# A change to a kernel

A Trainium2 kernel in Tile. Each change is traced through the code before it is run; then its result is given, and at the end why.

## The inputs

From the reference program:

~~~python
D_MODEL = 1024
BATCH = 1
SEQ = 256
DEPTH = 1
CHUNK = 64
N_MEM = 256
N_BRANCH = 4
MIX_W = D_MODEL // 2
CONV_WIDTH = 31
GLA_H = 4
GLA_DK = MIX_W // (2 * GLA_H)
GLA_DV = MIX_W // GLA_H
GLA_LOWRANK = 16
GLA_TAU = 16.0
SB_DH = 64
SB_H = MIX_W // SB_DH
SB_BLOCK = 128
LRU_BLOCKS = 8
LRU_BW = MIX_W // LRU_BLOCKS
LRU_CONV = 4
LRU_C = 8.0
MEM_H = 4
MEM_DH = D_MODEL // MEM_H
N_EXPERTS = 32
TOP_K = 4
MOE_FF = D_MODEL
SWIGLU_LIMIT = 7.0
SWIGLU_ALPHA = 1.702
MOE_BLOCK = 128
LN_EPS = 1e-5
DEEPNORM_ALPHA = (2 * DEPTH) ** 0.25
DEEPNORM_BETA = (8 * DEPTH) ** -0.25
IN_SIZES = (MIX_W, MIX_W,
            GLA_H * GLA_DK, GLA_H * GLA_DK, GLA_H * GLA_DV, GLA_H * GLA_DV, GLA_LOWRANK,
            SB_H * SB_DH, SB_H * SB_DH, SB_H * SB_DH,
            MIX_W, MIX_W,
            N_BRANCH * D_MODEL)
IN_COLS = sum(IN_SIZES)
SPLIT_POINTS = tuple(int(v) for v in np.cumsum(IN_SIZES)[:-1])
kernel_name = "hybrid_streaming_encoder_deepnorm_moe"
~~~

The reference program's inputs, by name, type and shape:

~~~text
x: float32 [1, 256, 1024]
mem: float32 [1, 256, 1024]
ln0_g: float32 [1024]
ln0_b: float32 [1024]
w_in: float32 [1, 1024, 9232]
b_in: float32 [1, 9232]
conv_a_w: float32 [1, 31, 512]
conv_a_b: float32 [1, 512]
ln_a_g: float32 [1, 512]
ln_a_b: float32 [1, 512]
gla_wa2: float32 [1, 16, 256]
gla_ba: float32 [1, 256]
gla_norm_g: float32 [1, 128]
conv_d_w: float32 [1, 4, 512]
conv_d_b: float32 [1, 512]
lru_wa: float32 [1, 8, 64, 64]
lru_ba: float32 [1, 512]
lru_wx: float32 [1, 8, 64, 64]
lru_bx: float32 [1, 512]
lru_lambda: float32 [1, 512]
w_branch: float32 [1, 4, 512, 1024]
w_out: float32 [1, 1024, 1024]
b_out: float32 [1, 1024]
ln1_g: float32 [1, 1024]
ln1_b: float32 [1, 1024]
ca_wq: float32 [1, 1024, 1024]
ca_wk: float32 [1, 1024, 1024]
ca_wv: float32 [1, 1024, 1024]
ca_wo: float32 [1, 1024, 1024]
ln2_g: float32 [1, 1024]
ln2_b: float32 [1, 1024]
router_w: float32 [1, 1024, 32]
router_b: float32 [1, 32]
moe_w1: float32 [1, 32, 1024, 2048]
moe_b1: float32 [1, 32, 2048]
moe_w2: float32 [1, 32, 1024, 1024]
moe_b2: float32 [1, 32, 1024]
ln3_g: float32 [1, 1024]
ln3_b: float32 [1, 1024]
~~~

## The kernel

This version passes the check below. Parts that the changes do not touch are left out, as marked.

~~~python
from contextlib import ExitStack
import concourse.bass as bass
import concourse.tile as tile
from concourse import mybir
from concourse._compat import with_exitstack
F32 = mybir.dt.float32
F32R = mybir.dt.float32r
BF16 = mybir.dt.bfloat16
I32 = mybir.dt.int32
AF = mybir.ActivationFunctionType
ALU = mybir.AluOpType
AX = mybir.AxisListType
ET = mybir.EngineType
PSUM = bass.MemoryType.PSUM
P = 128
D = 1024
T = 256
# ... lines 18 to 28 stand in the diff
GATE_ALPHA = 1.702
LIMIT = 7.0
NEG = -1.0e30
BIG = 1024.0
_COLS = {}
_n = 0
for _name, _w in (("b0", 20), ("b1", 52), ("blr", 1), ("ln0g", 8), ("ln0b", 8), ("caw", 124), ("cab", 4),
                  ("lnag", 4), ("lnab", 4), ("gba", 2), ("gng", 1), ("cdw", 16), ("cdb", 4), ("lba", 4),
                  ("lbx", 4), ("lam", 4), ("ln1g", 8), ("ln1b", 8), ("ln2g", 8), ("ln2b", 8)):
    _COLS[_name] = _n
    _n += _w
NCOL = _n
@with_exitstack
def hybrid_layer_kernel(ctx: ExitStack, tc: tile.TileContext, t, dbg=None):
    nc = tc.nc
    V, A, G, PE, S = nc.vector, nc.scalar, nc.gpsimd, nc.tensor, nc.sync
    ctx.enter_context(tc.manual_schedule())
    def dump(name, ap):
        if dbg and name in dbg:
            S.dma_start(dbg[name], ap)
    xrow = t["x"].rearrange("b (n p) d -> p (b n) d", p=P)
    cp = ctx.enter_context(tc.tile_pool(name="consts", bufs=1))
    slots = {}
    def open_ring(names, **kw):
        pool = ctx.enter_context(tc.tile_pool(name="ring_" + names[0], bufs=1, reuse_waits="tile", **kw))
        slots.update((n, pool) for n in names)
    def slot(where, shape, name, dt=F32):
        return slots[where].tile(shape, dt, tag=where, name=name)
    open_ring(["m", "raw0", "raw1", "hi0", "hi1", "hi2", "lo0", "lo1", "lo2"])
    pre = ctx.enter_context(ExitStack())
    pmm = pre.enter_context(tc.tile_pool(name="pmm", bufs=2, space=PSUM, reuse_waits="tile"))
    pax = pre.enter_context(tc.tile_pool(name="pax", bufs=2, space=PSUM, reuse_waits="tile"))
    pzs = ExitStack()
    pz = pzs.enter_context(tc.tile_pool(name="pz", bufs=4, space=PSUM, side="right", reuse_waits="tile"))
# ... lines 63 to 69 left out
    cols = cp.tile([P, NCOL], F32, name="cols")
    def col(name, j=0, rows=P):
        o = _COLS[name] + j
        return cols[:rows, o:o + 1]
    def bias_col(c):
        return col("b0", c // P) if c < 2560 else col("b1", (c - 2576) // P)
    ident = cp.tile([P, P], F32, name="ident")
    G.memset(ident, 0.0)
    G.affine_select(out=ident, in_=ident, compare_op=ALU.not_equal, fill=1.0, base=0, pattern=[[-1, P]],
                    channel_multiplier=1)
    eps = cp.tile([P, 1], F32, name="eps")
    G.memset(eps, EPS)
    def aggr(pool, st, tag):
        mv = pool.tile([P, 2], F32, tag=tag + "mv", name=tag + "mv", bufs=2)
        V.bn_aggr(mv, st)
        rstd = pool.tile([P, 1], F32, tag=tag + "rs", name=tag + "rs", bufs=2)
        A.activation(rstd, mv[:, 1:2], AF.Sqrt, bias=eps)
        return mv[:, 0:1], rstd
    def norm(x, mean, rstd):
        V.reciprocal(rstd, rstd)
        V.tensor_scalar(x, x, mean, rstd, ALU.subtract, ALU.mult)
# ... lines 91 to 93 left out
    def mm3(out, wa, xa, ks, first=True, last=True):
# ... lines 95 to 101 left out
    class Unit:
# ... lines 103 to 105 left out
        def load(self):
            where = "m" if self.i == 2 else f"raw{(self.i - (self.i > 2)) % 2}"
# ... lines 108 to 125 left out
    chains, conv, heavy = [], [None], []
# ... lines 127 to 146 left out
    def step(n=1):
        for _ in range(n):
            i = st_["done"]
            prime(i + 3, i + 2)
            advance()
            prime(i + 4, i + 3)
            r = queue[i].run(queue[i].w)
            next(r)
            advance()
            for _ in r:
                pass
            st_["done"] += 1
    def cm(ps, j, w, x, k, off=0):
# ... lines 160 to 167 left out
    def psum():
        pool, tag = pms[pmi[0] % len(pms)]
        pmi[0] += 1
        return pool.tile([P, 2, T], F32, tag=tag, name="ps_mm")
    def to_cm(xn, n, dst, g, b, alloc=None):
        for q in range(2):
            ps = alloc() if alloc else pax.tile([P, 4, P], F32, tag="ax", name="ps_tr")
            for j in range(4):
                k = 4 * q + j
                PE.transpose(ps[:, j, :], xn[:, k * P:(k + 1) * P], ident)
            for j in range(4):
                k = 4 * q + j
                o = dst[:, k, n * P:(n + 1) * P]
                if q:
                    V.tensor_scalar(o, ps[:, j, :], col(g, k), col(b, k), ALU.mult, ALU.add)
                else:
                    A.activation(o, ps[:, j, :], AF.Identity, bias=col(b, k), scale=col(g, k))
# ... lines 185 to 205 left out
    def eva_g(q):
        def f(ps):
            sg = ttile(ap, 512, "a_sg").rearrange("p (b t) -> p b t", b=2)
# ... lines 209 to 213 left out
    def ttile(pool, n, tag, bufs=None, dt=F32):
# ... lines 215 to 239 left out
    to_cm(xt[1], 1, hTf, "ln0g", "ln0b", lambda: pz.tile([P, 4, P], F32, tag="z", name="ps_tr"))
# ... lines 241 to 253 left out
    G.affine_select(out=ntri, in_=nones, compare_op=ALU.is_ge, fill=0.0, base=0, pattern=[[-1, P]],
                    channel_multiplier=1)
# ... lines 256 to 259 left out
    for j in (0, 2):
        G.affine_select(out=zmask[:, j, :], in_=zmask[:, j, :], compare_op=ALU.is_gt, fill=NEG, base=0,
                        pattern=[[1, P]], channel_multiplier=-1)
    cmaskf = bp.tile([P, P], F32, name="cmaskf")
    G.memset(cmaskf, 1.0)
    G.affine_select(out=cmaskf, in_=cmaskf, compare_op=ALU.is_ge, fill=0.0, base=0, pattern=[[1, P]],
                    channel_multiplier=-1)
# ... lines 267 to 308 left out
        ps_m = pax.tile([P, T], F32, tag="ax", name="ps_am")
# ... lines 310 to 315 left out
        ps_m = pax.tile([P, T], F32, tag="ax", name="ps_av")
# ... lines 317 to 334 left out
    tcp = xc_.enter_context(tc.tile_pool(name="br_c", bufs=1, reuse_waits="tile"))
# ... lines 336 to 392 left out
                ps = pax.tile([P, T], F32, tag="ax", name="ps_yc")
# ... lines 394 to 402 left out
    tb = xs.enter_context(tc.tile_pool(name="br_b", bufs=1, side="right", reuse_waits="tile"))
    b16, e1, e2, e3 = (ttile(tb, 512, n) for n in ("b16", "e1", "e2", "e3"))
# ... lines 405 to 413 left out
        ps_l = pax.tile([16, T], F32, tag="ax", name="ps_lr")
# ... lines 415 to 419 left out
        ps_x = pax.tile([P, 2, T], F32, tag="ax", name="ps_ga")
# ... lines 421 to 426 left out
        A.activation(e2, e2, AF.Exp, scale=-1.0)
        A.activation(e2, e2, AF.Ln, bias=1.0)
# ... lines 429 to 432 left out
        b3 = b16.rearrange("p (c s) -> p c s", s=64)
        V.tensor_tensor(e3.rearrange("p (c s) -> p c s", s=64), b3[:, :, 63:64].to_broadcast([P, 8, 64]), b3, ALU.subtract)
        A.activation(e1, b16, AF.Exp, scale=1.0 / 16.0)
        A.activation(e2, b16, AF.Exp, scale=-1.0 / 16.0)
        A.activation(e3, e3, AF.Exp, scale=1.0 / 16.0)
# ... lines 438 to 460 left out
    def chain_b():
# ... lines 462 to 466 left out
            ps = pax.tile([P, 4, P], F32, tag="ax", name="ps_st")
# ... lines 468 to 478 left out
        ps = pax.tile([P, 4, P], F32, tag="ax", name="ps_ke")
# ... lines 480 to 488 left out
            ps = pax.tile([P, 2, P], F32, tag="ax", name="ps_kv")
# ... lines 490 to 501 left out
        for n in range(NT):
            for par in range(2):
                hr = slice(par * 64, par * 64 + 64)
                ps = pax.tile([P, 2, P], F32, tag="ax", name="ps_o")
                for j in range(2):
                    h = 2 * j + par
                    PE.matmul(ps[:, j, :], st[:, n, h, :], vb[:, n, h * P:(h + 1) * P], start=True, stop=False,
                              skip_group_check=True)
# ... lines 510 to 545 left out
    td = xs.enter_context(tc.tile_pool(name="br_d", bufs=1, side="right", reuse_waits="tile"))
# ... lines 547 to 563 left out
    def chain_d():
# ... lines 565 to 574 left out
        A.activation(l_e, l_e, AF.Exp, scale=-1.0)
# ... lines 576 to 591 left out
        t2 = xd2.enter_context(tc.tile_pool(name="br_d2", bufs=1, reuse_waits="tile"))
        dr, di, th = (b4(ttile(t2, 4 * T, n)) for n in ("d_r", "d_i", "d_th"))
        ri = (dr, di)
        for m in range(2):
            for q in range(2):
                ps = psum()
                for j in range(2):
                    c = 2 * q + j
                    for par in range(2):
                        rows = slice(par * 64, (par + 1) * 64)
                        PE.matmul(ps[rows, j, :], lru[rows, m, c, :], xc[rows, c, :], start=True, stop=True,
                                  skip_group_check=True)
# ... lines 604 to 619 left out
        A.activation(th, th, AF.Sqrt, scale=-1.0)
# ... lines 621 to 645 left out
            g = ap.tile([P, 2, T], F32, tag="gate", name="gate", bufs=4)
# ... lines 647 to 715 left out
    pm4 = pm4s.enter_context(tc.tile_pool(name="pm4", bufs=4, space=PSUM, side="right", reuse_waits="tile"))
# ... lines 717 to 725 left out
    p3 = small.enter_context(tc.tile_pool(name="p3", bufs=1, side="right", reuse_waits="tile"))
# ... lines 727 to 781 left out
    def unit_v(q):
        def run(w):
# ... lines 784 to 788 left out
            v_done.append(q)
        queue.append(Unit(t["ca_wv"][q], KD, 256, run))
    def half(ps, n, w, ks, first, last):
        sl = slice(n * P, (n + 1) * P)
        mm3(ps, (lambda i: oT[0][:, i, sl], lambda i: oT[1][:, i, sl]),
            (lambda i: w[0][:, i, :], lambda i: w[1][:, i, :]), ks, first, last)
    def eva_o(q, n, ps):
        sl = slice(q * 256, (q + 1) * 256)
        V.scalar_tensor_tensor(h[:, n, sl], h[:, n, sl], ALPHA, ps, ALU.mult, ALU.add)
        V.bn_stats(st2[n][:, q, :], h[:, n, sl])
    def unit_o(q):
        def run(w):
            ps = [psum()[:, 0, :] for _ in range(NT)]
            if q == 0:
                half(ps[0], 0, w, range(6), True, False)
                yield
                half(ps[1], 1, w, range(6), True, False)
                for n in range(NT):
                    half(ps[n], n, w, range(6, 8), False, True)
                    eva_o(q, n, ps[n])
            elif q == 1:
                for n in range(NT):
                    half(ps[n], n, w, range(8), True, True)
                    eva_o(q, n, ps[n])
                    if n == 0:
                        yield
# ... lines 815 to 829 stand in the diff
    unit_k(0)
    for q in range(4):
        unit_out(q)
    for q in range(1, 4):
        unit_k(q)
    for q in range(4):
        unit_q(q)
# ... lines 837 to 840 left out
    chains.append(chain_a())
    chains.append(chain_mem())
    until(NMIX)
    assert not chains, chains
    dump("merged", merged)
    br.close()
    open_ring(["k", "v", "ah", "al", "e1", "e2", "b"])
    rt = ctx.enter_context(tc.tile_pool(name="routing", bufs=1, reuse_waits="tile"))
    merged_x = (slot("ah", [P, KD, T], "merged_hi", F32R), slot("al", [P, KD, T], "merged_lo", F32R))
    for q in range(4):
        sl = slice(2 * q, 2 * q + 2)
# ... lines 852 to 858 stand in the diff
    for kind in GROUPS:
        groups.append([(free_ranks[c].pop(0), c) for c in KINDS[kind]])
    assert not any(free_ranks.values()), free_ranks
# ... lines 862 to 876 stand in the diff
            e = index[r]
        return t[name][bass.ds(e, 1), rows, :].rearrange("o p c -> (o p) c")
    def load_experts(n):
        while loaded[0] < min(n, len(stream)):
            where = ring_order[loaded[0]]
            which, r, k = stream[loaded[0]]
            loaded[0] += 1
            if which == 0:
# ... lines 885 to 897 stand in the diff
    ones32 = p3.tile([P, NE], F32, name="ones32")
    iota = rt.tile([P, T + FB], F32, name="iota")
    aident = rt.tile([P, P], F32, name="aident")
# ... lines 901 to 913 stand in the diff
        G.memset(ones32, 1.0)
        G.iota(iota, pattern=[[1, T + FB]], base=-int(BIG), channel_multiplier=0, allow_small_or_imprecise_dtypes=True)
        G.memset(aident, 0.0)
        G.affine_select(out=aident, in_=aident, compare_op=ALU.not_equal, fill=ALPHA, base=0, pattern=[[-1, P]],
                        channel_multiplier=1)
        G.iota(tie[:, :NE], pattern=[[-1, NE]], base=NE - 1, channel_multiplier=0, allow_small_or_imprecise_dtypes=True)
        G.iota(tie[:, NE:], pattern=[[0, 1]], base=NE - 1, channel_multiplier=-1, allow_small_or_imprecise_dtypes=True)
        G.iota(ecol[:, 0:1], pattern=[[0, 1]], base=0, channel_multiplier=1, allow_small_or_imprecise_dtypes=True)
        for j in range(4):
# ... lines 923 to 937 stand in the diff
                sl = slice(q * D, (q + 1) * D)
                A.copy(b1s[:rows, sl], b1f[:rows, sl])
# ... lines 940 to 945 stand in the diff
    hf = slot("f", [P, KD, T], "h1T_f")
    g1, b1 = bcast("ln1_g"), bcast("ln1_b")
    def chain_ln1():
        mr = [aggr(p3, st1[n], "l1") for n in range(NT)]
        for n in range(NT):
            norm(h[:, n, :], *mr[n])
        yield
        to_cm(h[:, 0, :], 0, hf, "ln1g", "ln1b")
        yield
        to_cm(h[:, 1, :], 1, hf, "ln1g", "ln1b")
# ... lines 956 to 962 left out
    chains.append(chain_ln1())
    step(3)
    qT = slot("m", [P, KD, T], "qT")
    v_done = []
    oT = []
    def chain_att(hd):
        yield
        pr = p3.tile([P, NT, T], F32, tag="pr", name="pr", bufs=4)
        ps = pax.tile([P, NT, T], F32, tag="ax", name="ps_sc")
# ... lines 972 to 974 left out
        mx_ = p3.tile([P, NT], F32, tag="mx", name="mx", bufs=2)
        sm = p3.tile([P, NT], F32, tag="sm", name="sm", bufs=2)
        V.tensor_reduce(mx_, ps, AX.X, ALU.max, negate=True)
        for n in range(NT):
            A.activation(pr[:, n, :], ps[:, n, :], AF.Exp, bias=mx_[:, n:n + 1], accum_out=sm[:, n:n + 1])
        V.reciprocal(sm, sm)
        V.tensor_tensor(pr, pr, sm[:, :, None].to_broadcast([P, NT, T]), ALU.mult)
        while hd not in v_done:
            yield
        pt = p3.tile([P, 2, T], F32, tag="pt", name="pt", bufs=2)
        ps = pax.tile([P, 2, T], F32, tag="ax", name="ps_pt")
        for n in range(NT):
            for m in range(2):
                PE.transpose(ps[:, m, n * P:(n + 1) * P], pr[:, n, m * P:(m + 1) * P], ident)
        V.tensor_copy(pt, ps)
        yield
        if not oT:
            oT.extend([slot("ah", [P, KD, T], "oT_hi", F32R), slot("al", [P, KD, T], "oT_lo", F32R)])
        ps = pax.tile([P, 2, T], F32, tag="ax", name="ps_ov")
        for j in range(2):
            for m in range(2):
                PE.matmul(ps[:, j, :], vm[:, m, (2 * hd + j) * P:(2 * hd + j + 1) * P], pt[:, m, :], start=m == 0, stop=m == 1)
        sl = slice(2 * hd, 2 * hd + 2)
        split(ps, oT[0][:, sl, :], oT[1][:, sl, :])
    step(4)
    load_experts(3)
    step(4)
    load_experts(5)
# ... lines 1003 to 1021 stand in the diff
    kg = rt.tile([P, 2, NT, NE], F32, name="kg")
    kgT = rt.tile([P, 2 * T], F32, name="kgT")[96:]
# ... lines 1024 to 1038 stand in the diff
        V.tensor_scalar(eq, lg, thr, None, ALU.is_equal)
        V.tensor_scalar(nd, m8[:, 0:4], thr, None, ALU.is_equal)
        V.tensor_reduce(sm, nd, AX.X, ALU.add)
        yield
# ... lines 1043 to 1052 stand in the diff
            PE.matmul(ps, onesb, mskb[:, 0, :], start=True, stop=False)
        PE.matmul(ps, tri, mskb[:, n, :], start=n == 0, stop=True)
        V.scalar_tensor_tensor(key[:, n, :], m, -BIG, ps, ALU.mult, ALU.add)
    def gates_of(n, m, ex):
        s2 = r("s2", 1)
# ... lines 1058 to 1075 stand in the diff
            for cap in sorted({c for _, c in group}, reverse=True):
                rs = [r for r, c in group if c == cap]
                w = len(rs) * cap
                V.tensor_tensor(sg[:, n, c0:c0 + w].rearrange("p (e s) -> p e s", s=cap),
                                iota[:, None, :cap].to_broadcast([P, len(rs), cap]),
                                key[:, n, rs[0]:rs[-1] + 1, None].to_broadcast([P, len(rs), cap]), ALU.is_equal)
# ... lines 1082 to 1108 stand in the diff
    for n in range(NT):
# ... lines 1110 to 1124 stand in the diff
    over = p3.tile([1, NE], F32, name="over")
    novr = p3.tile([1, 1], F32, name="novr")
# ... lines 1127 to 1147 stand in the diff
                      skip_group_check=True)
    small.close()
    pre.close()
    open_ring(["n"], side="right")
    mp = ctx.enter_context(tc.tile_pool(name="moe", bufs=1, side="right", reuse_waits="tile"))
    xg = mp.tile([P, KD, P], F32, name="xg")
    ph = ctx.enter_context(tc.tile_pool(name="ph", bufs=1, space=PSUM, reuse_waits="tile"))
    py = ctx.enter_context(tc.tile_pool(name="py", bufs=2, space=PSUM, reuse_waits="tile"))
    def one_bank(shape, name):
        return py.tile(shape, F32, tag="y", name=name)
# ... lines 1158 to 1164 stand in the diff
        if cap == 64:
            return hp_[m][i * 64:i * 64 + 64, :]
        return hp_[0][(2 * m + i) * 32:(2 * m + i) * 32 + 32, :]
    def up(r, cap, x, weight, hp_=None):
        if hp_ is None:
            hp_ = [one_bank([P, 512], "ps_h") for _ in range(2)] if cap == 128 else []
            hp_ += two_banks("ps_h")
        mi = [(m, i) for m in range(2) for i in range(2)]
        for m, i in mi:
            c = (2 * m + i) * 512
            PE.matmul(up_out(cap, hp_, m, i), sel[:96, r:r + 1].to_broadcast([96, cap]), b1s[:, c:c + 512],
                      start=True, stop=False, skip_group_check=True)
        for k in range(KD):
            w = weight(k)
            for m, i in mi:
                c = (2 * m + i) * 512
                PE.matmul(up_out(cap, hp_, m, i), x[:, k, :], w[:, c:c + 512], start=False, stop=k == KD - 1,
                          skip_group_check=True)
        return hp_
    def swiglu(cap, hp_, act):
        for i in range(2 if cap == 128 else 1):
            rows = slice(0, 128 if cap > 32 else 64)
            g, sg = act[rows, i * 512:(i + 1) * 512], mp.tile([P, 512], F32, tag="sg", name="sg")[rows]
            hg, hl = hp_[2 * i][rows, :], hp_[2 * i + 1] if cap > 32 else hp_[0][64:, :]
            V.tensor_scalar(g, hg, LIMIT, None, ALU.min)
            A.activation(sg, g, AF.Sigmoid, scale=GATE_ALPHA)
            if cap > 32:
                lin = hl
            else:
                lin = mp.tile([P, 512], F32, tag="lin", name="lin")[rows]
            V.tensor_scalar(lin, hl, LIMIT, -LIMIT, ALU.min, ALU.max)
            V.scalar_tensor_tensor(g, lin, 1.0, g, ALU.add, ALU.mult)
            V.tensor_tensor(g, g, sg, ALU.mult)
    def transpose_act(cap, act, at):
        rows = 128 if cap > 32 else 64
        for i in range(2 if cap == 128 else 1):
            ps = one_bank([P, 4, rows], "ps_at")
            for j in range(4):
                PE.transpose(ps[:, j, :], act[:rows, i * 512 + j * P:i * 512 + (j + 1) * P], ident[:rows, :rows])
            if cap == 128:
                V.tensor_copy(at[:, 4 * i:4 * i + 4, :], ps)
            else:
                V.tensor_copy(at.rearrange("p (i j) s -> p j i s", i=2), ps.rearrange("p j (i s) -> p j i s", i=2))
        return at
    def at_tile(cap, tag):
        return mp.tile([P, KD * (P if tag == "at" else FB)], F32, tag=tag, name=tag)[:, :KD * cap].rearrange("p (k s) -> p k s", k=KD)
    def scatter(r, cap, off, tag):
        m = 1 if cap == 128 else 2
        sg = mp.tile([P, NT, P], F32, tag="sc", name="sc")[:, :, :m * cap]
        for n in range(NT):
            V.tensor_scalar(sg[:, n].rearrange("p (a s) -> p a s", a=m), iota[:, None, off:off + cap].to_broadcast([P, m, cap]),
                            key[:, n, r:r + 1], gate[:, n, r:r + 1], ALU.is_equal, ALU.mult)
        ps = one_bank([P, NT, P], "ps_sc")[:m * cap]
        for n in range(NT):
            PE.transpose(ps[:, n, :], sg[:, n], ident)
        o = mp.tile([P, NT, P], F32, tag=tag, name=tag)[:m * cap]
        A.copy(o, ps)
        return o
    def down(cap, at, weight, tag="y"):
        ps = [one_bank([P, 512], "ps_y") for _ in range(2 if cap == 128 else 1)]
        for k in range(KD):
            w = weight(k // 2)[:, k % 2, :]
            for q in range(2):
                if cap == 128:
                    o = ps[q]
                elif cap == 64:
                    o = ps[0][q * 64:q * 64 + 64, :]
                else:
                    o = ps[0][(2 * (k % 2) + q) * 32:(2 * (k % 2) + q) * 32 + 32, :]
                PE.matmul(o, at[:, k, :], w[:, q * 512:(q + 1) * 512], start=k < (2 if cap == 32 else 1),
                          stop=k >= KD - (2 if cap == 32 else 1), skip_group_check=True)
        y = mp.tile([P, D if tag == "y" else 512], F32, tag=tag, name=tag)
        if cap == 128:
            A.copy(y[:, :512], ps[0])
            V.tensor_copy(y[:, 512:], ps[1])
        elif cap == 64:
            A.copy(y[:, :512], ps[0])
        else:
            A.copy(y[:64, :512], ps[0][:64, :])
            V.tensor_tensor(y[:64, :512], y[:64, :512], ps[0][64:, :], ALU.add)
        return y
    def combine(cap, y, sc, last=False):
        for n in range(NT):
            for q in range(2):
                if cap == 128:
                    a, b = sc[:, n, :], y[:, q * 512:(q + 1) * 512]
                else:
                    rows = slice(q * cap, q * cap + cap)
                    a, b = sc[rows, n, :], y[rows, :512]
                PE.matmul(acc[n][q], a, b, start=False, stop=last, skip_group_check=True)
    act0 = mp.tile([P, D], F32, name="act0")
    def more_tokens():
        some = [ET.PE, ET.Activation, ET.DVE, ET.SP]
        n_over = nc.values_load(order[0:1, 2 * NE:], engines=some, min_val=0, max_val=NE)
        with tc.If(n_over > 0, preferred_fallthrough_block=False):
            for r in range(NE):
                n_r = nc.values_load(order[0:1, NE + r:NE + r + 1], engines=some, min_val=0, max_val=T)
# ... lines 1262 to 1272 stand in the diff
                        sg = mp.tile([P, NT, P], F32, tag="sc", name="sg1")
                        for n in range(NT):
                            V.tensor_tensor(sg[:, n, :FB], iota[:, off:off + FB], key[:, n, r:r + 1].to_broadcast([P, FB]),
                                            ALU.is_equal)
                        pss = two_banks("ps_g")
                        gather_mm(pss, sg, FB)
                        xo = at_tile(FB, "ao")
                        gather_out(pss, xo, FB)
                        ho = up(r, FB, xo, weight1, [one_bank([P, 512], "ps_ho") for _ in range(2)])
                        act = mp.tile([P, 512], F32, tag="yo", name="yo")
                        swiglu(FB, ho, act)
                        so = scatter(r, FB, off, "to")
                        at = transpose_act(FB, act, at_tile(FB, "ao"))
                        ws = {}
                        def weight2_once(k):
                            if k not in ws:
# ... lines 1289 to 1295 stand in the diff
        c0 = 0
        for r, c in g:
# ... lines 1298 to 1347 stand in the diff
        return slice(q * 512, (q + 1) * 512)
    def stats(n, q):
        V.bn_stats(st[n][:, q, :], acc[n][q])
        if q:
            mr.append(aggr(mp, st[n], "l3"))
    def centre(n, q):
        V.scalar_tensor_tensor(r[:, n, sl(q)], acc[n][q], mr[n][0], g3[:, sl(q)], ALU.subtract, ALU.mult)
    def scale(n, q):
        o = r[:, n, sl(q)]
        if q == 0:
            V.scalar_tensor_tensor(o, o, mr[n][1], b3_[:, sl(q)], ALU.mult, ALU.add)
        else:
            A.mul(o, o, mr[n][1])
            G.tensor_tensor(o, o, b3_[:, sl(q)], ALU.add)
    def store(n, q):
        S.dma_start(orow[:, n, sl(q)], r[:, n, sl(q)])
# ... lines 1364 to 1366 left out
    V.reciprocal(mr[0][1], mr[0][1])
    scale(0, 1)
# ... lines 1369 to 1372 left out
    V.reciprocal(mr[1][1], mr[1][1])
    scale(1, 1)
    centre(0, 0)
    scale(0, 0)
# ... lines 1377 to 1385 left out
def _layout(inputs):
# ... lines 1387 to 1394 left out
    cols = np.concatenate(
# ... lines 1396 to 1431 left out
~~~

## The check

Each version is built for the chip and then run in the instruction-level simulator with its race detector on. The run must end, and the outputs must be finite and agree with the reference within bounds. A version can fail by a data race, a semaphore race, a deadlock, NaN or inf, wrong values, a read of memory that it has not written, or a refusal by the build. The simulator fills memory that was never written with NaN and refuses most reads of bytes that still belong to an earlier tile. Tile gives a tile its slot at its first write; tiles of one tag take their slots in the order in which the code first writes them, while other ready work may be reordered; a deadlock over slots is found when the kernel is built.

## Change 1, to the kernel above

~~~diff
--- before.py
+++ after.py
@@ -18,11 +18,11 @@
 NT = 2
 KD = 8
 NE = 32
-CAPS = [128] * 5 + [64] * 11 + [32] * 16
-GROUPS = "ABBABABABABCBSB"
-KINDS = {"A": (128,), "B": (64, 32, 32), "C": (64, 64), "S": (64,)}
+AHEAD = [0, NE - 1]
+CAPS = [64] * 2 + [128] * 4 + [64] * 10 + [32] * 16
+GROUPS = "CBBABABABABCBB"
+KINDS = {"A": (128,), "B": (64, 32, 32), "C": (64, 64)}
 FB = 64
-MORE_AT = 16
 POOL_PART = 5
 EPS = 1e-5
 ALPHA = 2.0 ** 0.25
@@ -815,15 +815,30 @@
             elif q == 2:
                 w2 = (w, queue[st_["done"] + 1].w)
                 pss = (ps, [psum()[:, 0, :] for _ in range(NT)])
-                for n in range(NT):
-                    for i in range(2):
-                        half(pss[i][n], n, w2[i], range(8), True, True)
-                        eva_o(2 + i, n, pss[i][n])
-                        if n == 1 and i == 0:
-                            ln2_in(0)
-                    if n == 0:
-                        ln2_norm(0)
-                        yield
+                half(pss[0][0], 0, w2[0], range(8), True, True)
+                eva_o(2, 0, pss[0][0])
+                h_in(0, 0, 4)
+                half(pss[1][0], 0, w2[1], range(8), True, True)
+                eva_o(3, 0, pss[1][0])
+                ln2_stats(0)
+                yield
+                h_in(1, 0, 4)
+                half(pss[0][1], 1, w2[0], range(8), True, True)
+                eva_o(2, 1, pss[0][1])
+                h_in(0, 4, 8)
+                half(pss[1][1], 1, w2[1], range(4), True, False)
+                logits(0, 0, 8)
+                logits(1, 0, 4)
+                h_in(1, 4, 6)
+                half(pss[1][1], 1, w2[1], range(4, 8), False, True)
+                ln2_norm(0)
+                choice[0] = choose(0)
+                next(choice[0])
+                eva_o(3, 1, pss[1][1])
+                ln2_stats(1)
+                h_in(1, 6, 8, True)
+                logits(1, 4, 6)
+                logits(1, 6, 8)
             else:
                 yield
         queue.append(Unit(t["ca_wo"][q], KD, 256, run))
@@ -852,7 +867,8 @@
         split(merged[:, sl, :], merged_x[0][:, sl, :], merged_x[1][:, sl, :])
     kT = slot("k", [P, KD, T], "kT")
     vm = slot("v", [P, NT, D], "vm")
-    ring = ["e1", "e2", "f", "x0", "x1", "k", "m", "raw0", "raw1", "hi1", "lo1", "hi2", "lo2", "hi0", "lo0", "ah", "al", "b", "n"]
+    ring = ["e1", "e2", "f", "x0", "x1", "k", "m", "raw0", "raw1", "hi1", "lo1", "hi2", "lo2", "hi0", "lo0", "ah", "al", "v", "b",
+            "n"]
     ring_order = ring * (12 * NE // len(ring) + 2)
     free_ranks = {c: [r for r in range(NE) if CAPS[r] == c] for c in set(CAPS)}
     groups = []
@@ -862,15 +878,14 @@
     units = [u for g in groups for u in g]
     stream = []
     for i, (r, _) in enumerate(units + [(None, 0)]):
-        if r is not None:
-            stream += [(0, r, k) for k in range(KD)]
-        if i != 1:
-            stream += [(1, units[max(i - 1, 0)][0], k) for k in range(KD // 2)]
-    w1, w2, index = [[] for _ in range(NE)], [[] for _ in range(NE)], {0: 0}
+        first = [(0, r, k) for k in range(KD)] if r is not None else []
+        second = [(1, units[i - 1][0], k) for k in range(KD // 2)] if i else []
+        stream += second + [(2, None, 0)] + first if i == NE - 1 else first + second
+    w1, w2, index, gb3 = [[] for _ in range(NE)], [[] for _ in range(NE)], {}, []
     loaded = [0]
     def expert_rows(name, r, rows, e=None):
-        if r == 0:
-            return t[name][0, rows, :]
+        if r < len(AHEAD):
+            return t[name][AHEAD[r], rows, :]
         if e is None:
             if r not in index:
                 index[r] = nc.values_load(order[0:1, r:r + 1], engines=[ET.SP], min_val=0, max_val=NE - 1)
@@ -885,13 +900,20 @@
                 w = slot(where, [P, 2 * D], "w1")
                 S.dma_start(w, expert_rows("moe_w1", r, slice(k * P, (k + 1) * P)))
                 w1[r].append(w)
+            elif which == 2:
+                w = slot(where, [P, 2, D], "gb3")
+                for j in range(2):
+                    S.dma_start(w[:, j, :], t["ln3_" + "gb"[j]].rearrange("(o d) -> o d", o=1).to_broadcast([P, D]))
+                gb3.append(w)
             else:
                 w = slot(where, [P, 2, D], "w2")
                 S.dma_start(w, expert_rows("moe_w2", r, slice(k * 256, (k + 1) * 256)).rearrange("(j p) c -> p j c", p=P))
                 w2[r].append(w)
-    misc = slot("b", [P, 2 * D], "misc")
-    rw = misc[:, 0:KD * NE].rearrange("p (k e) -> p k e", k=KD)
-    rb = misc[:, KD * NE:(KD + 1) * NE]
+    rwf, rwg = (p3.tile([P, KD, NE], F32, name=n) for n in ("rw", "rwg"))
+    rb = p3.tile([P, NE], F32, name="rb")
+    rsum = p3.tile([NE, 2], F32, name="rsum")
+    rgb = p3.tile([P, 2, NE], F32, name="rgb")
+    gb2 = slot("b", [P, 2, D], "gb2")
     b1f = slot("e1", [96, 2 * D], "b1f")
     tri = p3.tile([P, P], BF16, name="tri")
     onesb = p3.tile([P, P], BF16, name="onesb")
@@ -901,13 +923,17 @@
     b12 = rt.tile([P, 2 * D], BF16, name="b12")
     b1s, b2 = b12[:96], b12[96:].bitcast(F32)
     sel = rt.tile([P, NE], BF16, name="sel")
-    self_ = p3.tile([P, NE], F32, name="selF")
+    self_ = rt.tile([P, NE], F32, name="selF")
     tie = p3.tile([P, NE + 1], F32, name="tie")
     ecol = p3.tile([P, 2], BF16, name="ecol")
     caps = p3.tile([1, NE], F32, name="caps")
     def chain_const():
-        S.dma_start(rw, t["router_w"])
+        S.dma_start(rwf, t["router_w"])
         S.dma_start(rb, t["router_b"].rearrange("(o d) -> o d", o=1).to_broadcast([P, NE]))
+        for j in range(2):
+            S.dma_start(gb2[:, j, :], t["ln2_" + "gb"[j]].rearrange("(o d) -> o d", o=1).to_broadcast([P, D]))
+        o = _COLS["ln2g"]
+        G.tensor_tensor(rwg, rwf, cols[:, o:o + KD, None].to_broadcast([P, KD, NE]), ALU.mult)
         G.memset(tri, 1.0)
         G.affine_select(out=tri, in_=tri, compare_op=ALU.is_gt, fill=0.0, base=0, pattern=[[1, P]], channel_multiplier=-1)
         G.memset(onesb, 1.0)
@@ -923,15 +949,25 @@
             rows = slice(32 * j, 32 * j + 32)
             if j:
                 G.tensor_scalar(tie[rows, NE:], tie[rows, NE:], float(32 * j), None, ALU.add)
-            G.memset(tie[32 * j:32 * j + 1, NE:], BIG * BIG)
-        G.memset(tie[:, 0:1], BIG * BIG)
+            for i, e in enumerate(AHEAD):
+                G.affine_select(out=tie[rows, NE:], in_=tie[rows, NE:], compare_op=ALU.not_equal, fill=BIG * BIG / (i + 1),
+                                base=-e, pattern=[[0, 1]], channel_multiplier=1)
+        for i, e in enumerate(AHEAD):
+            G.memset(tie[:, e:e + 1], BIG * BIG / (i + 1))
         for c in sorted(set(CAPS)):
             ranks = [r for r in range(NE) if CAPS[r] == c]
-            G.memset(caps[:, ranks[0]:ranks[-1] + 1], float(c))
+            for r in ranks:
+                if r - 1 not in ranks:
+                    n = next(n for n in range(1, NE + 1) if r + n not in ranks)
+                    G.memset(caps[:, r:r + n], float(c))
         for j in range(3):
             S.dma_start(b1f[32 * j:32 * j + 32, :], t["moe_b1"])
         yield
         yield
+        ps = pax.tile([NE, 2], F32, tag="ax", name="ps_rs")
+        for k in range(KD):
+            PE.matmul(ps, rwf[:, k, :], cols[:, o + k:o + k + KD + 1:KD], start=k == 0, stop=k == KD - 1)
+        V.tensor_copy(rsum, ps)
         for rows in (96, 64, 32):
             for q in range(2):
                 yield
@@ -940,6 +976,11 @@
                 if rows > 32:
                     V.tensor_tensor(b1f[:rows - 32, sl], b1f[:rows - 32, sl], b1s[:rows - 32, sl], ALU.subtract)
         S.dma_start(b2, t["moe_b2"])
+        ps = pax.tile([P, 2, NE], F32, tag="ax", name="ps_rgb")
+        for j in range(2):
+            PE.matmul(ps[:, j, :], rsum[:, j:j + 1].to_broadcast([NE, P]), ident[:NE, :NE], start=True, stop=True)
+        V.tensor_scalar(rgb[:, 0, :], ps[:, 0, :], -1.0, None, ALU.mult)
+        V.tensor_tensor(rgb[:, 1, :], ps[:, 1, :], rb, ALU.add)
     chains.append(chain_const())
     step(5)
     h1x = (slot("ah", [P, KD, T], "h1T_hi", F32R), slot("al", [P, KD, T], "h1T_lo", F32R))
@@ -1003,19 +1044,31 @@
     st2 = [p3.tile([P, 4, 6], F32, tag="st", bufs=4, name=f"st2{n}") for n in range(NT)]
     scr = p3.tile([P, 1], F32, name="scr")
     h2T = [None]
+    mr2, choice, ps_lg = {}, {}, {}
+    def ln2_stats(n):
+        mv = p3.tile([P, 2], F32, tag="l2mv", name="l2mv", bufs=2)
+        V.bn_aggr(mv, st2[n])
+        rstd = p3.tile([P, 1], F32, tag="l2rs", name="l2rs", bufs=2)
+        A.activation(rstd, mv[:, 1:2], AF.Sqrt, bias=eps)
+        mr2[n] = (mv[:, 0:1], rstd)
     def ln2_norm(n):
-        norm(h[:, n, :], *aggr(p3, st2[n], "l2"))
-    def ln2_in(n):
-        to_cm(h[:, n, :], n, h2T[0], "ln2g", "ln2b", lambda: psum()[:, :, :].rearrange("p a (b c) -> p (a b) c", c=P))
-    step(2)
-    assert not chains, chains
-    h2T[0] = slot("v", [P, KD, T], "h2T")
-    A.activation(scr, eps, AF.Sqrt)
-    load_experts(12)
-    step(2)
-    ln2_norm(1)
-    gate = p3.tile([P, NT, NE], F32, name="gate")
-    key = p3.tile([P, NT, NE], F32, name="key")
+        mean, rstd = mr2[n]
+        nmr = p3.tile([P, 1], F32, tag="l2nm", name="l2nm", bufs=2)
+        V.reciprocal(rstd, rstd)
+        V.tensor_scalar(nmr, mean, rstd, -1.0, ALU.mult, ALU.mult)
+        A.activation(h[:, n, :], h[:, n, :], AF.Identity, bias=nmr, scale=rstd)
+    def h_in(n, k0, k1, on_v=False):
+        ps = psum().rearrange("p a (b c) -> p (a b) c", c=P)
+        for k in range(k0, k1):
+            PE.transpose(ps[:, k - k0, :], h[:, n, k * P:(k + 1) * P], ident)
+        (V.tensor_copy if on_v else A.copy)(h2T[0][:, k0:k1, n * P:(n + 1) * P], ps[:, :k1 - k0, :])
+    def logits(n, k0, k1):
+        if k0 == 0:
+            ps_lg[n] = pax.tile([P, NE], F32, tag="ax", name="ps_lg")
+        for k in range(k0, k1):
+            PE.matmul(ps_lg[n], h2T[0][:, k, n * P:(n + 1) * P], rwg[:, k, :], start=k == 0, stop=k == KD - 1)
+    gate = rt.tile([P, NT, NE], F32, name="gate")
+    key = rt.tile([P, NT, NE], F32, name="key")
     mskb4 = p3.tile([P, NT, 4 * NE], BF16, name="mskb")
     mskb = mskb4[:, :, :NE]
     order = rt.tile([1, 2 * NE + 1], I32, name="order")
@@ -1024,15 +1077,12 @@
     gT = kgT[:, T:]
     def r(nm, w=NE):
         return p3.tile([P, w], F32, tag="r_" + nm, name="r_" + nm, bufs=2)
-    def logits(n):
-        ps = pax.tile([P, NE], F32, tag="ax", name="ps_lg")
-        for k in range(KD):
-            PE.matmul(ps, h2T[0][:, k, n * P:(n + 1) * P], rw[:, k, :], start=k == 0, stop=k == KD - 1)
-        return ps
-    def choose(n, ps):
+    def choose(n):
         lg, m8, eq, ceq, nd, ex, sm, m, ng = (r("lg"), r("m8", 8), r("eq"), r("ceq"), r("nd", 4), r("ex"),
                                               r("sum", 1), r("mask"), r("ng", 1))
-        V.tensor_tensor(lg, ps, rb, ALU.add)
+        mean, rstd = mr2[n]
+        V.scalar_tensor_tensor(lg, rgb[:, 0, :], mean, ps_lg[n], ALU.mult, ALU.add)
+        V.scalar_tensor_tensor(lg, lg, rstd, rgb[:, 1, :], ALU.mult, ALU.add)
         dump(f"lg_{n}", lg)
         V.max(m8, lg)
         thr = m8[:, 3:4]
@@ -1043,10 +1093,12 @@
         V.tensor_tensor_scan(ceq, ones32, eq, 0.0, ALU.mult, ALU.add)
         V.tensor_scalar(ng, m8[:, 0:1], -1.0, None, ALU.mult)
         V.scalar_tensor_tensor(eq, ceq, sm, eq, ALU.is_le, ALU.mult)
-        A.activation(ex, lg, AF.Exp, bias=ng)
         V.scalar_tensor_tensor(m, lg, thr, eq, ALU.is_gt, ALU.add)
         V.tensor_copy(mskb4[:, n, :].rearrange("p (j e) -> p j e", j=4), m[:, None, :].to_broadcast([P, 4, NE]))
-        yield m, ex
+        yield m, (ex, lg, ng)
+    def exps(ex, lg, ng):
+        A.activation(ex, lg, AF.Exp, bias=ng)
+        return ex
     def place(n, m):
         ps = pax.tile([P, NE], F32, tag="ax", name="ps_pos")
         if n:
@@ -1058,18 +1110,27 @@
         V.scalar_tensor_tensor(ex, ex, 1.0, m, ALU.mult, ALU.mult, accum_out=s2)
         V.reciprocal(s2, s2)
         V.tensor_scalar(gate[:, n, :], ex, s2, None, ALU.mult)
+    step(2)
+    assert not chains, chains
+    h2T[0] = slot("v", [P, KD, T], "h2T")
+    A.activation(scr, eps, AF.Sqrt)
+    load_experts(12)
+    step(2)
+    ln2_norm(1)
+    m0, ex0 = next(choice[0])
     A.activation(scr, eps, AF.Exp)
-    c0 = choose(0, logits(0))
-    next(c0)
-    ln2_in(1)
-    m0, ex0 = next(c0)
+    c1 = choose(1)
+    next(c1)
+    place(0, m0)
+    m1, ex1 = next(c1)
+    place(1, m1)
+    ex0, ex1 = exps(*ex0), exps(*ex1)
     pm4s.close()
     pacc = ctx.enter_context(tc.tile_pool(name="pacc", bufs=1, space=PSUM, side="right", reuse_waits="tile"))
     acc = [[pacc.tile([P, 512], F32, name=f"acc{n}{q}") for q in range(2)] for n in range(NT)]
     def residual(n):
-        for k in range(KD):
-            PE.matmul(acc[n][k // 4][:, k % 4 * P:(k % 4 + 1) * P], h2T[0][:, k, n * P:(n + 1) * P], aident,
-                      start=k % 4 == 0, stop=False, skip_group_check=True)
+        for q in range(2):
+            PE.matmul(acc[n][q], aident, h[:, n, q * 512:(q + 1) * 512], start=True, stop=False, skip_group_check=True)
     def onehot(sg, key, group):
         for n in range(NT):
             c0 = 0
@@ -1082,27 +1143,18 @@
                 c0 += w
             yield
         yield
-    def gather_mm(pss, sg, w):
-        for k in range(KD):
+    def gather_mm(pss, sg, w, ks=range(KD)):
+        for k in ks:
             for n in range(NT):
                 PE.matmul(pss[k // 4][:, k % 4 * w:(k % 4 + 1) * w], h[:, n, k * P:(k + 1) * P], sg[:, n, :w],
                           start=n == 0 and k % 4 == 0, stop=n == NT - 1, skip_group_check=True)
     def gather_out(pss, xg, w):
-        for k in range(KD):
-            o, ps = xg[:, k, :w], pss[k // 4][:, k % 4 * w:(k % 4 + 1) * w]
-            if k < 4:
-                A.activation(o, ps, AF.Identity, bias=col("ln2b", k), scale=col("ln2g", k))
-            else:
-                V.tensor_scalar(o, ps, col("ln2g", k), col("ln2b", k), ALU.mult, ALU.add)
+        for i in range(2):
+            (V.tensor_copy if i else A.copy)(xg[:, 4 * i:4 * i + 4, :w], pss[i][:, :4 * w].rearrange("p (k s) -> p k s", k=4))
     sg0 = rt.tile([P, NT, P], F32, tag="sg2", name="sg2")
-    one0 = onehot(sg0, key, groups[0])
-    lg1 = logits(1)
-    place(0, m0)
-    residual(0)
-    c1 = choose(1, lg1)
-    next(c1)
-    next(one0)
-    m1, ex1 = next(c1)
+    for n in range(NT):
+        V.tensor_tensor(sg0[:, n, :].rearrange("p (e s) -> p e s", s=FB), iota[:, None, :FB].to_broadcast([P, 2, FB]),
+                        key[:, n, AHEAD[0]:AHEAD[1] + 1:AHEAD[1] - AHEAD[0], None].to_broadcast([P, 2, FB]), ALU.is_equal)
     krow = p3.tile([P, NE + 1], F32, name="krow")
     rank = p3.tile([P, 1], F32, name="rank")
     ps = pax.tile([P, NE + 1], F32, tag="ax", name="ps_cnt")
@@ -1110,15 +1162,15 @@
         PE.matmul(ps[:, :NE], onesb, mskb[:, n, :], start=n == 0, stop=n == NT - 1)
     for n in range(NT):
         PE.matmul(ps[:, NE:], mskb4[:, n, :], onesb[:, 0:1], start=n == 0, stop=n == NT - 1)
-    place(1, m1)
     V.scalar_tensor_tensor(krow, ps, float(NE), tie, ALU.mult, ALU.add)
     V.tensor_copy(ecol[:, 1:2], ps[:, NE:])
     V.scalar_tensor_tensor(self_, krow[:, :NE], krow[:, NE:], ones32, ALU.is_gt, ALU.mult, accum_out=rank)
     V.tensor_scalar(sel, iota[:, :NE], BIG, rank, ALU.add, ALU.is_equal)
+    gather_mm(acc[1], sg0, P, range(4))
     ps = pax.tile([P, 2 * NE], F32, tag="ax", name="ps_ord")
     for i in range(2):
         PE.matmul(ps[0:1, i * NE:(i + 1) * NE], ecol[0:32, i:i + 1], sel[0:32, :], start=True, stop=True)
-    next(one0)
+    gather_mm(acc[1], sg0, P, range(4, KD))
     V.tensor_copy(order[:, :2 * NE], ps[0:1, :])
     load_experts(len(ring) - 1)
     dump("order", order)
@@ -1127,21 +1179,9 @@
     V.scalar_tensor_tensor(over, ps[0:1, NE:], 1.0, caps, ALU.mult, ALU.is_gt, accum_out=novr)
     V.tensor_copy(order[:, 2 * NE:], novr)
     V.tensor_copy(self_, sel)
-    gather_mm(acc[1], sg0, P)
     gates_of(0, m0, ex0)
     gates_of(1, m1, ex1)
     A.activation(scr, eps, AF.Sigmoid)
-    ps = pax.tile([P, 2 * T], F32, tag="ax", name="ps_kgT")[96:]
-    for i, a in enumerate((key, gate)):
-        for n in range(NT):
-            PE.matmul(ps[:, i * T + n * P:i * T + (n + 1) * P], a[:, n, :], ident, start=True, stop=True)
-    V.tensor_copy(kgT, ps)
-    ps = pax.tile([P, 2, NT, NE], F32, tag="ax", name="ps_kg")
-    for i in range(2):
-        for n in range(NT):
-            PE.matmul(ps[:, i, n, :], kgT[:, i * T + n * P:i * T + (n + 1) * P], self_[96:, :], start=True, stop=True)
-    V.tensor_copy(kg, ps)
-    key, gate = kg[:, 0], kg[:, 1]
     def bias2(n):
         for q in range(2):
             PE.matmul(acc[n][q], gT[:, n * P:(n + 1) * P], b2[:, q * 512:(q + 1) * 512], start=False, stop=False,
@@ -1158,7 +1198,28 @@
     def two_banks(name):
         ps = ph.tile([P, 2, 512], F32, tag="h", name=name)
         return [ps[:, i, :] for i in range(2)]
-    gather_out(acc[1], xg, P)
+    for k in range(KD):
+        o, ps = xg[:, k, :], acc[1][k // 4][:, k % 4 * P:(k % 4 + 1) * P]
+        if k < 4:
+            A.activation(o, ps, AF.Identity, bias=col("ln2b", k), scale=col("ln2g", k))
+        else:
+            V.tensor_scalar(o, ps, col("ln2g", k), col("ln2b", k), ALU.mult, ALU.add)
+    for j in range(2):
+        for n in range(NT):
+            G.tensor_tensor(h[:, n, :], h[:, n, :], gb2[:, j, :], ALU.add if j else ALU.mult)
+    def by_rank_t():
+        ps = one_bank([P, 2 * T], "ps_kgT")[96:]
+        for i, a in enumerate((key, gate)):
+            for n in range(NT):
+                PE.matmul(ps[:, i * T + n * P:i * T + (n + 1) * P], a[:, n, :], ident, start=True, stop=True)
+        V.tensor_copy(kgT, ps)
+    def by_rank():
+        ps = one_bank([P, 2, NT, NE], "ps_kg")
+        for i in range(2):
+            for n in range(NT):
+                PE.matmul(ps[:, i, n, :], kgT[:, i * T + n * P:i * T + (n + 1) * P], self_[96:, :], start=True, stop=True)
+        V.tensor_copy(kg, ps)
+        return kg[:, 0], kg[:, 1]
     def up_out(cap, hp_, m, i):
         if cap == 128:
             return hp_[2 * i + m]
@@ -1262,11 +1323,11 @@
                 with tc.If(n_r > CAPS[r], preferred_fallthrough_block=False):
                     e = nc.values_load(order[0:1, r:r + 1], engines=[ET.Activation], min_val=0, max_val=NE - 1) if r else None
                     def weight1(k):
-                        w = slot("v", [P, 2 * D], "w1")
+                        w = slot(spare, [P, 2 * D], "w1")
                         A.dma_start(w, expert_rows("moe_w1", r, slice(k * P, (k + 1) * P), e))
                         return w
                     def weight2(k):
-                        w = slot("v", [P, 2, D], "w2")
+                        w = slot(spare, [P, 2, D], "w2")
                         A.dma_start(w, expert_rows("moe_w2", r, slice(k * 256, (k + 1) * 256), e).rearrange("(j p) c -> p j c", p=P))
                         return w
                     for off in range(CAPS[r], T, FB):
@@ -1289,7 +1350,6 @@
                                 ws[k] = weight2(k)
                             return ws[k]
                         combine(FB, down(FB, at, weight2_once, "yo"), so)
-    at = y = None
     eps3 = mp.tile([P, 1], F32, name="eps3")
     firsts, place_in = {}, {}
     for gi, g in enumerate(groups):
@@ -1298,50 +1358,51 @@
             place_in[r] = slice(c0, c0 + c)
             c0 += c
         firsts[g[-1][0]] = gi + 1
-    for i in range(NE + 1):
-        r, cap = units[i] if i < NE else (None, 0)
+    spare, result = ring_order[len(stream):len(stream) + 2]
+    for i in range(NE):
+        r, cap = units[i]
         pr, pcap = units[i - 1] if i else (None, 0)
-        load_experts(min(12 * i + 36, 12 * MORE_AT + 8 + len(ring)) if i <= MORE_AT else 12 * i + 36)
-        nxt = groups[firsts[r]] if r is not None and firsts.get(r, len(groups)) < len(groups) else None
+        last = i == NE - 1
+        load_experts(12 * i + 36)
+        nxt = groups[firsts[r]] if firsts.get(r, len(groups)) < len(groups) else None
         if nxt:
             sg2 = rt.tile([P, NT, P], F32, tag="sg2", name="sg2")
             list(onehot(sg2, key, nxt))
-        if i and cap == 128:
+        if i and (cap == 128 or last):
             sc = scatter(pr, pcap, 0, "ta")
-        if i < NE:
-            hp_ = up(r, cap, xg[:, :, place_in[r]], w1[r].__getitem__)
-        if i and cap != 128:
+        if last:
+            combine(pcap, down(pcap, at, w2[pr].__getitem__), sc)
+            more_tokens()
+        hp_ = up(r, cap, xg[:, :, place_in[r]], w1[r].__getitem__)
+        if i and cap != 128 and not last:
             sc = scatter(pr, pcap, 0, "ta")
-        if i < NE:
-            swiglu(cap, hp_, act0)
-        if i > 1:
+        if i == 0:
+            by_rank_t()
+        if last:
+            sc = scatter(r, cap, 0, "ta")
+        swiglu(cap, hp_, act0)
+        if last:
+            A.activation(eps3, eps, AF.Sqrt)
+        if i and not last:
             y = down(pcap, at, w2[pr].__getitem__)
-        if i == NE:
-            A.activation(eps3, eps, AF.Sqrt)
         if i == 0:
+            residual(0)
+            key, gate = by_rank()
             residual(1)
         if nxt:
             pss = two_banks("ps_g")
             w = sum(c for _, c in nxt)
             gather_mm(pss, sg2, w)
             gather_out(pss, xg, w)
-        if i < NE:
-            at = transpose_act(cap, act0, at_tile(cap, "at"))
-        if i == 0:
-            y = down(cap, at, w2[r].__getitem__)
-        else:
-            combine(pcap, y, sc, i == NE)
+        at = transpose_act(cap, act0, at_tile(cap, "at"))
+        if i and not last:
+            combine(pcap, y, sc)
         if i in range(NE - 8, NE - 8 + NT):
             bias2(i - NE + 8)
-        if i == MORE_AT:
-            more_tokens()
-    free = iter(ring_order[len(stream):])
-    g3 = slot(next(free), [P, D], "g3")
-    b3_ = slot(next(free), [P, D], "b3")
-    S.dma_start(g3, t["ln3_g"].rearrange("(o d) -> o d", o=1).to_broadcast([P, D]))
-    S.dma_start(b3_, t["ln3_b"].rearrange("(o d) -> o d", o=1).to_broadcast([P, D]))
+    combine(cap, down(cap, at, w2[r].__getitem__), sc, True)
+    g3, b3_ = gb3[0][:, 0, :], gb3[0][:, 1, :]
     orow = t["out"].rearrange("b (n p) d -> p (b n) d", p=P)
-    r = slot(next(free), [P, NT, D], "r")
+    r = slot(result, [P, NT, D], "r")
     st = [mp.tile([P, 2, 6], F32, name=f"l3st{n}") for n in range(NT)]
     mr = []
     def sl(q):
~~~

### Trace

1. The hunks, in order.
- Constants: `AHEAD = [0, 31]`, new `CAPS` and `GROUPS`; `MORE_AT` goes.
- `unit_o`, q = 2: five `h_in` calls take `psum()` tiles; `logits` uses tag `ax`.
- Ring: "v" joins, 20 slots. Stream: new order, entry `gb3`, static rows for ranks 0 and 1.
- Tiles: `rw`, `rwg`, `rb`, `rsum`, `rgb` in `p3`; `gb2` in "b"; `selF`, `gate`, `key` move to `rt`.
- `chain_const`: fills `tie` and `caps`; adds `ps_rs`, `ps_rgb`.
- LN2 and `choose`: logits from raw `h`.
- `residual`, `gather_out`, `sg0` rewritten; `gather_mm` split by k.
- After `small.close()`: GpSimd affine on `h`; `by_rank_t`, `by_rank` use tag `y`.
- Main loop: 32 trips, `more_tokens` in the last, slots `spare`, `result`.

2. Group counts. `GROUPS` holds 4 A, 8 B, 2 C: 128 × 4, 64 × 12, 32 × 16, matching `CAPS`. The C groups take ranks (0, 1) and (12, 13), contiguous as `onehot` needs. The `caps` runs are 0:2, 6:16, 2:6 and 16:32, which cover all 32 columns.

3. Router algebra. `cols[:, o + k:o + k + KD + 1:KD]` picks `ln2g` k and `ln2b` k; at k = 7 the slice ends at o + 16 = `NCOL`. So `rsum` holds g·W and b·W. `ps_rgb` broadcasts them over partitions with two single matmuls, neither accumulating. `choose` forms rstd·(h·gW − mean·ΣgW) + b·W + `rb`, the affine LayerNorm times W. Each VectorE call has at most one PSUM tensor input, the limit in the Trainium skill, "PSUM — Partial Sum Buffer". The GpSimd operands `rwg`, `rwf`, `cols`, `h`, `gb2` are in SBUF.

4. Does `h_in` see finished, un-normalised columns? Columns 0:512 of both tiles are written at q = 0, 1. `h_in(0, 4, 8)` follows `eva_o(3, 0)` and precedes `ln2_norm(0)`. `h_in(1, 4, 6)` follows `eva_o(2, 1)`, and `h_in(1, 6, 8)` follows `eva_o(3, 1)`; `ln2_norm(1)` comes after `step(2)`. Every `logits` range follows the `h_in` that writes it, and `rstd` is inverted once, before `choose` reads it.

5. Tag `ax`, two slots. `ps_lg[0]` and `ps_lg[1]` hold both, in separate banks. `place(0, m0)` asks for a third only after `next(choice[0])` and `next(c1)` have read them. The `r_` tags have two slots for two tiles. The list `pms` is left out. On the printed lines at most `pss[1][1]` stays open across an `h_in`, so two `psum()` tiles must be live at once, and `pm4` has four slots.

6. Ranks. Fills of 2^20 and 2^19 exceed 256 × 32 + 31 and stay exact in fp32, so expert 0 gets rank 0 and expert 31 rank 1, as `expert_rows` assumes. `sel[:96]` and `self_[96:]` need the fill in all four quadrants. With `base=-e` on `tie[rows, NE:]` that holds if the channel counts from the slice's first partition. The Trainium skill does not say. This stays open; the other reading gives wrong values.

7. First gather. `key[:, n, 0:32:31]` selects experts 0 and 31, both written by `place` before `sg0`. `range(4)` fills `acc[1][0]` and `range(4, KD)` fills `acc[1][1]`, each with one `start` at n = 0, k % 4 = 0. Later column blocks find their bits clear and overwrite, then n = 1 adds. This gather reads normalised `h`, and the evacuation applies g and b. The GpSimd lines then scale `h` in place, after those reads by Tile's dependency tracking. Later gathers and `residual` read the affine `h`, so plain copies are right.

8. Reads after `small.close()`. `by_rank_t` reads `key`, `gate`; `by_rank` reads `kgT`, `self_`. All sit in `rt` now. `V.tensor_copy(self_, sel)` writes `self_` first. `key, gate = by_rank()` runs at i = 0; the first by-rank uses, `onehot` and `scatter`, come at i = 1, because `firsts` is keyed on rank 1.

9. Stream by hand. Loads 0–7 are w1 of rank 0, 8–15 w1 of rank 1, 16–19 w2 of rank 0, all static, so `load_experts(12)` and `load_experts(19)` need no `order`. Trip i ≥ 1 starts at 8 + 12(i − 1). Trip 31: 368–371 w2 of unit 30, 372 `gb3`, 373–380 w1, then 381–384 w2. The total is 385, and `12 * i + 36` stays ahead of each use.

10. Can the extended slots close a cycle? Load 17 takes "v" and waits for the last `logits`. Load 18 takes "b" and waits for the GpSimd affine lines, which stand later in the code. Those depend on `gather_mm` and the early `gb2` DMA, and on no load from 18 on. Load 18 is first read by `down` at i = 1. Elsewhere load n waits for readers of n − 20, and TensorE consumes in stream order, so the waits point backwards.

11. The conditional block. All loads are issued by i = 30 (396 > 385). Load 384 waits on load 364, w2 of unit 29, read at i = 30, before the `If`. `spare` is index 385, slot "k", last held by load 365; `result` is 386, slot "m", load 366; both are read out at i = 30. `gb3`'s slot would be reused at 392, which never comes. Entering `more_tokens`, `combine` has consumed `y` and `sc`, and no `h` or `y` PSUM tile is held.

12. PSUM in the loop: `pacc` 4 banks, `ph` 2, `py` 2, total 8. `ps_kgT` is 512 fp32, one bank. At i = 0 the cap is 64, so `up` takes only `ph`, leaving `py` for the two rank tiles. `residual(1)` restarts `acc[1]` after its evacuation into `xg`; both residuals precede the first `combine` at i = 1. In the last trip `down` reads the old `at` before `transpose_act` takes the tag, and the final `combine` uses the second `sc`. Middle trips such as i = 8 (cap 128) scatter before `up` claims both `y` slots.

13. SBUF. `p3` gains about 2.4 KiB and gives up 640 B to `rt`. The other pools are left out, so the total cannot be formed.

14. Weighing. No traced line yields a certain fault. Two possible ones remain: a refusal for space, met first at build, and wrong ranks from step 6. The riskiest new access with printed deciding lines is load 18 into "b" over `gb2`; it is closed by the `G.tensor_tensor(h[:, n, :], ...)` lines, whose inputs need no later load. The version is expected to pass.

Verdict before the run: it passes the check (chance of passing: 77 in 100).

### Result

The version failed with a data race.

~~~text
PsumBankConflict: PSUM bank conflict (core 0): PE WRITE(acc00_5013) and the earlier PE WRITE(acc00_5013) both use PSUM bank 4, partitions 0-31, and nothing orders them: the earlier instruction is PE instruction #5223 and engine PE is only synchronized with PE instructions through #5218. PSUM collision: two Tensor Engine matmuls from different row tiles (stationary operands at SBUF partitions 0 and 96, tiling mode 32x128) write the same PSUM bank quadrant (partitions 0-127 and 0-127) without ordering. The PE array runs different row tiles of one tiling mode concurrently; on trn2 this is NRT error 1004 (PSUM_COLLISION) at 4 or more fp32 columns per matmul and silently wrong sums at 1-2 columns.
Prior Instruction I-8327 :  PE Matmult wait:S[DVE_49]>=747 out=[dt.float32@acc00_5013_set:[[512, 128], [1, 512]]] in=[dt.float32@y_8317_set:[[1024, 32], [1, 512]], dt.float32@ta_8292_set:[[256, 32], [1, 128]]] start_tensor_calc=False stop_tensor_calc=False tile_size=(32, 128) tile_position=(0, 0) 
Current Instruction I-8331 :  PE Matmult out=[dt.float32@acc00_5013_set:[[512, 128], [1, 512]]] in=[dt.float32@b12_3451_set+98304:[[1024, 32], [1, 512]], dt.float32@kgT_4638_set+49408:[[512, 32], [1, 128]]] start_tensor_calc=False stop_tensor_calc=False tile_size=(32, 128) tile_position=(96, 0) 
~~~

## Trying a fix

At trip i = 24 `combine` is followed at once by `bias2(0)`. I-8327 is `combine` with n = 0, q = 0: 32 rows of `ta` and `y` at partition 0. I-8331, four instructions on, is `bias2`: `kgT` and `b12` at partition 96. Both write `acc00` in 32x128 mode, and nothing makes PE wait past #5218. The new `GROUPS` set this off. Units 21-23 are a B and 24, 25 a C, so `pcap` at i = 24 is 32; before, units 23 and 24 were the C, and both bias trips followed 64-row combines. A repair has to put each `bias2` behind a 64-row `combine`, again another tiling mode. Trips 25 and 26 do so. Swapping the two calls would only turn the collision round. No other printed accumulation pairs two 32-row tiles in one bank without a wait.

~~~diff
--- before.py
+++ after.py
@@ -1398,6 +1398,6 @@
         if i and not last:
             combine(pcap, y, sc)
-        if i in range(NE - 8, NE - 8 + NT):
-            bias2(i - NE + 8)
+        if i in range(NE - 7, NE - 7 + NT):
+            bias2(i - NE + 7)
     combine(cap, down(cap, at, w2[r].__getitem__), sc, True)
     g3, b3_ = gb3[0][:, 0, :], gb3[0][:, 1, :]
~~~

At i = 25 and 26 the previous units are 24 and 25, both cap 64, so `bias2` follows 64-row tiles, the pairing that the passing version had. The next `combine` waits for a `y` copied out of `down` matmuls that follow `bias2`, so 32-row tiles at i = 27 are ordered too. Counts and space stay the same, and both biases still precede the final stop. The remaining risk is a fault hidden in the last trips, around `more_tokens`, or wrong values from step 6. Chance of passing: 84 in 100.

The patched version passed the check.

The run confirms the cure in the simulator: each bias follows a 64-row `combine`, with no wait added; the patched version was not run on a chip. Only the bias trips move, one later, and nothing of the change is given up. The forecast's "32-row tiles at i = 27" is false: unit 26 has cap 64, so they return at i = 28. Its "A repair has to put each `bias2` behind a 64-row `combine`" is too strict: a wait that orders the two matmuls would answer the rule as well. The fixed trip numbers still depend on `GROUPS`.

## Why change 1 failed

The rule that decides the case stands in the message and in the Trainium skill, "PSUM — Partial Sum Buffer", which agree: different row tiles of one tiling mode writing one bank and quadrant collide unless software orders them. In-order completion does not exclude overlap.

What protected the unchanged lines before was the contraction over 64 rows in the `combine` ahead of them, another tiling mode, and no wait.

The skill page reports error 1004 on trn2 for this pattern, so a chip is at risk; this pair on a chip is not run.

The trace in hindsight. No step visited `if i in range(NE - 8, NE - 8 + NT): bias2(i - NE + 8)`. Step 2 counted the groups, "matching `CAPS`", but never listed the cap per trip. Step 12 checked bank totals, slots and the order of `residual` and `combine`, at i = 0, 1, 8 and the last trip. It did not compare the row tiles of matmuls into `acc`, nor ask whether unchanged lines stay safe under a new `GROUPS`.

Expanding both strings gives `pcap` for each trip, and the printed `[96:]` slices and `rows` in `combine` give the row tiles.

The counts of steps 2, 9, 10, 11 and 13 hold on recount. Step 14's two possible faults, space and the `affine_select` ranks of step 6, sit in lines that the patched version keeps. It builds and matches the reference in the simulator; the ranks on a chip are not run.

To carry over. When a change reorders the units of a loop, list each trip's shape and revisit the unchanged lines that fire on a fixed trip number. For matmuls that write one PSUM bank and quadrant with no wait between them, compare contraction rows and start partition: the same tiling mode with different row tiles needs an ordering.
